# A change to a kernel

A Trainium2 kernel in Tile for eight cores. Each change is traced through the code before it is run; then its result is given, and at the end why.

## The inputs

From the reference program:

~~~python
D_MODEL = 2048
BATCH = 1
SEQ = 256
DEPTH = 1
ATTN_WIDTH = D_MODEL // 2
CONV_WIDTH = D_MODEL - ATTN_WIDTH
HEAD_DIM = 128
N_HEADS = ATTN_WIDTH // HEAD_DIM
IN_COLS = 3 * ATTN_WIDTH + 2 * CONV_WIDTH
BLOCK = 256
TOP_BLOCKS = 3
Q_CHUNK = 16
CONV_K = 31
N_BUCKETS = 32
MAX_DISTANCE = 128
N_GROUPS = 4
EXPERTS_PER_GROUP = 8
N_EXPERTS = N_GROUPS * EXPERTS_PER_GROUP
EXPERT_TOP_K = 2
D_EXPERT = 256
PLE_DIM = 256
ALPHA = (2 * DEPTH) ** 0.25
BETA = (8 * DEPTH) ** -0.25
LN_EPS = 1e-5
kernel_name = "hymba_moba_conformer_hmoe_deepnorm"
_drawn_inputs = setup_float32
def setup_float32(seed: int = 0) -> dict:
    key = jax.random.key(0)
    ks = jax.random.split(key, 24)
    f32 = jnp.float32
    nrm = lambda k, shape, s: jax.random.normal(k, shape, f32) * s
    return {
        "x": nrm(ks[0], (BATCH, SEQ, D_MODEL), 1.0),
        "p": nrm(ks[1], (DEPTH, BATCH, SEQ, PLE_DIM), 1.0),
        "w_in": nrm(ks[2], (DEPTH, D_MODEL, IN_COLS), D_MODEL ** -0.5),
        "conv_w": nrm(ks[3], (DEPTH, CONV_K, CONV_WIDTH), CONV_K ** -0.5),
        "conv_b": nrm(ks[4], (DEPTH, CONV_WIDTH), 0.02),
        "conv_ln_g": 1.0 + nrm(ks[5], (DEPTH, CONV_WIDTH), 0.02),
        "conv_ln_b": nrm(ks[6], (DEPTH, CONV_WIDTH), 0.02),
        "w_out": nrm(ks[7], (DEPTH, ATTN_WIDTH + CONV_WIDTH, D_MODEL), BETA * D_MODEL ** -0.5),
        "rel_bias": nrm(ks[8], (N_BUCKETS, N_HEADS), 0.5),
        "ln1_g": 1.0 + nrm(ks[9], (DEPTH, D_MODEL), 0.02),
        "ln1_b": nrm(ks[10], (DEPTH, D_MODEL), 0.02),
        "router_g_w": nrm(ks[11], (DEPTH, D_MODEL, N_GROUPS), D_MODEL ** -0.5),
        "router_g_b": nrm(ks[12], (DEPTH, N_GROUPS), 0.01),
        "router_e_w": nrm(ks[13], (DEPTH, D_MODEL, N_EXPERTS), D_MODEL ** -0.5),
        "router_e_b": nrm(ks[14], (DEPTH, N_EXPERTS), 0.01),
        "expert_w_gu": nrm(ks[15], (DEPTH, N_EXPERTS, D_MODEL, 2 * D_EXPERT), D_MODEL ** -0.5),
        "expert_w_down": nrm(ks[16], (DEPTH, N_EXPERTS, D_EXPERT, D_MODEL), BETA * D_EXPERT ** -0.5),
        "ln2_g": 1.0 + nrm(ks[17], (DEPTH, D_MODEL), 0.02),
        "ln2_b": nrm(ks[18], (DEPTH, D_MODEL), 0.02),
        "ple_w": nrm(ks[19], (DEPTH, PLE_DIM, D_MODEL), 0.5 * PLE_DIM ** -0.5),
        "ple_gate_w": nrm(ks[20], (DEPTH, D_MODEL, D_MODEL), D_MODEL ** -0.5),
    }
def setup_float32(seed=0):
    import zlib
    import numpy as np
    out = dict(_drawn_inputs(seed))
    spreads = {}
    factors = {'conv_b': 3.532,
     'conv_ln_g': 6.003,
     'conv_ln_b': 5.896,
     'router_g_b': 6.491,
     'router_e_b': 5.383,
     'ln2_g': 2.909,
     'ln2_b': 2.928}
    for name, (base, spread) in spreads.items():
        noise = np.random.default_rng([zlib.crc32(name.encode()), seed]).standard_normal(out[name].shape)
        drawn = base * np.exp(spread * noise) if base else spread * noise
        out[name] = __import__('jax').numpy.asarray(drawn.astype(out[name].dtype))
    for name, factor in factors.items():
        out[name] = (out[name] * factor).astype(out[name].dtype)
    return out
def setup_inputs():
    return {k: jnp.asarray(v).astype(jnp.bfloat16) for k, v in setup_float32(0).items()}
~~~

## The kernel

This version passes the check below.

~~~python
import math
import numpy as np
from concourse import mybir
import concourse.bass as bass
BF = mybir.dt.bfloat16
F32 = mybir.dt.float32
I32 = mybir.dt.int32
ALU = mybir.AluOpType
ACT = mybir.ActivationFunctionType
AX = mybir.AxisListType.X
MESH = ("core_a", "core_b", "hbm")
GROUPS = [list(range(8))]
ALPHA = 2.0 ** 0.25
EPS = 1e-5
NEG = -1e30
CAP = 64
def input_shard_spec():
    return {
        "conv_w": (None, None, MESH),
        "conv_b": (None, MESH),
        "conv_ln_g": (None, MESH),
        "conv_ln_b": (None, MESH),
        "rel_bias": (None, MESH),
        "expert_w_gu": (None, MESH, None, None),
        "expert_w_down": (None, MESH, None, None),
        "ple_w": (None, None, MESH),
        "ple_gate_w": (None, None, MESH),
    }
def _bucket_onehot():
    n_b, max_d = 32, 128
    x = np.arange(384)
    r = 255 - x
    n = np.maximum(r, 0)
    half = n_b // 2
    nf = np.maximum(n, half).astype(np.float32)
    large = half + (np.log(nf / np.float32(half)) / np.float32(math.log(max_d / half)) * np.float32(n_b - half)).astype(np.int32)
    large = np.minimum(large, n_b - 1)
    b = np.where(n < half, n, large)
    oh = np.zeros((33, 384), np.float32)
    for i in range(384):
        if r[i] >= 0:
            oh[b[i], i] = 1.0
        else:
            oh[32, i] = 1.0
    return oh
def kernel(tc, ins, outs):
    nc = tc.nc
    V, S, T, G = nc.vector, nc.scalar, nc.tensor, nc.gpsimd
    onehot_dram = nc.inline_tensor(_bucket_onehot(), name="bucket_onehot")
    scratch = nc.dram_tensor("rv_scratch", [512], BF)
    sync_dep = mybir.DependencyInfo(mybir.DependencyClass.Sync, mybir.DependencyReason.DATA)
    def send(cc, k, out, in_, **pattern):
        inc = cc.remote_dma_broadcast_einops(out, in_, remote_sem=cc.sems[k], **pattern)
        cc.wait_inc(cc.sems[k], inc, acquire=[out])
    with (
        tc.sbuf_pool(name="w", bufs=1) as wp,
        tc.sbuf_pool(name="c", bufs=1) as cp,
        tc.sbuf_pool(name="a", bufs=1) as ap,
        tc.sbuf_pool(name="t", bufs=4) as tp_,
        tc.sbuf_pool(name="b", bufs=5) as bp,
        tc.psum_pool(name="ps_mm", bufs=4) as pmm,
        tc.psum_pool(name="ps_sm", bufs=2) as psm,
        tc.psum_pool(name="ps_tp", bufs=2) as ptp,
    ):
        pid = nc.sync.partition_id()
        def rstd_of(mean, msq, n, nm):
            v = ap.tile([128, n], F32, name=nm + "_v")
            V.tensor_tensor(v[:], mean, mean, op=ALU.mult)
            V.tensor_tensor(v[:], msq, v[:], op=ALU.subtract)
            V.tensor_scalar(v[:], v[:], 0.0, EPS, op0=ALU.max, op1=ALU.add)
            y = ap.tile([128, n], I32, name=nm + "_y")
            V.tensor_scalar(y[:], v[:].bitcast(I32), 1, None, op0=ALU.arith_shift_right)
            V.tensor_scalar(y[:], y[:], -1, 0x5F3759DF, op0=ALU.mult, op1=ALU.add)
            V.tensor_scalar(v[:], v[:], -0.5, None, op0=ALU.mult)
            t = ap.tile([128, n], F32, name=nm + "_t")
            r = ap.tile([128, n], F32, name=nm + "_r")
            cur = y[:].bitcast(F32)
            for _ in range(3):
                V.tensor_tensor(t[:], cur, cur, op=ALU.mult)
                V.tensor_tensor(t[:], t[:], v[:], op=ALU.mult)
                V.scalar_tensor_tensor(r[:], t[:], 1.5, cur, op0=ALU.add, op1=ALU.mult)
                cur = r[:]
            return r
        diag = bp.tile([128, 31, 128], BF, name="diag", tag="big")
        x = bp.tile([128, 2, 2048], BF, name="x", tag="big")
        for c in range(4):
            nc.sync.dma_start(
                out=x[:, :, c * 512:(c + 1) * 512],
                in_=ins["x"][0, :, c * 512:(c + 1) * 512].rearrange("(i p) f -> p i f", p=128),
            )
        wi = wp.tile([128, 5, 16, 128], BF, name="wi", tag="wi")
        for j in (4, 3, 0, 1, 2):
            nc.sync.dma_start(
                out=wi[:, j],
                in_=ins["w_in"][0, :, bass.ds(pid * 128 + j * 1024, 128)].rearrange("(k p) c -> p k c", p=128),
            )
        cstk = cp.tile([34, 128], BF, name="cstk")
        S.dma_start(out=cstk[0:31, :], in_=ins["conv_w"][0])
        S.dma_start(out=cstk[31:32, :], in_=ins["conv_b"][:, :])
        S.dma_start(out=cstk[32:33, :], in_=ins["conv_ln_g"][:, :])
        S.dma_start(out=cstk[33:34, :], in_=ins["conv_ln_b"][:, :])
        relb = cp.tile([33, 1], BF, name="relb")
        V.memset(relb[:], NEG)
        S.dma_start(out=relb[0:32, :], in_=ins["rel_bias"][:, :])
        oh_f = cp.tile([33, 384], F32, name="oh_f")
        S.dma_start(out=oh_f[:], in_=onehot_dram[:])
        wo = wp.tile([128, 2, 2048], BF, name="wo", tag="wo")
        for r in (1, 0):
            nc.sync.dma_start(out=wo[:, r, :], in_=ins["w_out"][0, bass.ds(pid * 128 + r * 1024, 128), :])
        xown = ap.tile([128, 2, 256], BF, name="xown")
        for i in range(2):
            nc.sync.dma_start(
                out=xown[:, i, :],
                in_=ins["x"][0, bass.ds(pid * 16 + i * 128, 16), :].rearrange("a (q n) -> q a n", q=8),
            )
        lnp = {}
        def load_ln(nm):
            t = cp.tile([128, 256], BF, name=nm + "_t")
            src = ins[nm][0]
            nc.sync.dma_start(out=t[:], in_=bass.AP(tensor=src.tensor, offset=src.offset, ap=[[256, 8], [0, 16], [1, 256]]))
            lnp[nm] = t
        load_ln("ln1_g")
        load_ln("ln1_b")
        wrg = cp.tile([128, 8, 8], BF, name="wrg")
        nc.sync.dma_start(out=wrg[:], in_=ins["router_g_w"][0].rearrange("(q f h) e -> f q (h e)", q=8, h=2))
        wre = cp.tile([128, 8, 64], BF, name="wre")
        nc.sync.dma_start(out=wre[:], in_=ins["router_e_w"][0].rearrange("(q f h) e -> f q (h e)", q=8, h=2))
        rb = cp.tile([32, 36], BF, name="rb")
        nc.sync.dma_start(out=rb[:, 0:4], in_=ins["router_g_b"][0].partition_broadcast(32))
        nc.sync.dma_start(out=rb[:, 4:36], in_=ins["router_e_b"][0].partition_broadcast(32))
        paced = []
        def stream(out, in_, depth=3):
            d = nc.sync.dma_start(out=out, in_=in_)
            if len(paced) >= depth:
                tc.add_manual_dep(d.ins, paced[-depth].ins.name, sync_dep, reason="pace the weight stream")
            paced.append(d)
            return d
        wgu = []
        def load_gu(j):
            g = wp.tile([128, 16, 512], BF, name=f"wgu{j}", tag="wi" if j == 3 else f"wgu{j}")
            src = ins["expert_w_gu"][0, j].rearrange("(k p) c -> p k c", p=128)
            for k in range(8):
                stream(g[:, k * 2:(k + 1) * 2, :], src[:, k * 2:(k + 1) * 2, :])
            wgu.append(g)
        for j in range(3):
            load_gu(j)
        idb = cp.tile([128, 128], BF, name="idb")
        G.memset(idb[:], 1.0)
        G.affine_select(out=idb[:], in_=idb[:], pattern=[[-1, 128]], compare_op=ALU.is_equal, fill=0.0, base=0, channel_multiplier=1)
        idf = cp.tile([128, 128], F32, name="idf")
        V.tensor_copy(idf[:], idb[:])
        flip = cp.tile([128, 128], BF, name="flip")
        G.memset(flip[:], 1.0)
        G.affine_select(out=flip[:], in_=flip[:], pattern=[[1, 128]], compare_op=ALU.is_equal, fill=0.0, base=-127, channel_multiplier=1)
        upper = cp.tile([128, 128], BF, name="upper")
        G.memset(upper[:], 1.0)
        G.affine_select(out=upper[:], in_=upper[:], pattern=[[1, 128]], compare_op=ALU.is_gt, fill=0.0, base=0, channel_multiplier=-1)
        ones_b = cp.tile([128, 128], BF, name="ones_b")
        G.memset(ones_b[:], 1.0)
        ft = cp.tile([16, 8, 16], BF, name="ft")
        G.memset(ft[:], 1.0)
        G.affine_select(out=ft[:], in_=ft[:], pattern=[[0, 8], [1, 16]], compare_op=ALU.is_equal, fill=0.0, base=0, channel_multiplier=-1)
        ones_f = cp.tile([128, 1], F32, name="ones_f")
        G.memset(ones_f[:], 1.0)
        ones128 = cp.tile([128, 128], F32, name="ones128")
        G.memset(ones128[:], 1.0)
        mean8 = cp.tile([8, 128], F32, name="mean8")
        G.memset(mean8[:], 1.0 / 1024.0)
        iota_i = cp.tile([128, CAP], I32, name="iota_i")
        G.iota(iota_i[:], pattern=[[1, CAP]], base=0, channel_multiplier=0)
        iota_f = cp.tile([128, CAP], F32, name="iota_f")
        G.tensor_copy(iota_f[:], iota_i[:])
        oh_b = cp.tile([33, 384], BF, name="oh_b")
        G.tensor_copy(oh_b[:], oh_f[:])
        cps = ptp.tile([128, 128], BF, name="tp")
        T.transpose(cps[:, 0:34], cstk[:], idb[0:34, 0:34])
        cpar = cp.tile([128, 34], F32, name="cpar")
        V.tensor_copy(cpar[:], cps[:, 0:34])
        cparh = cp.tile([128, 34], F32, name="cparh")
        V.tensor_scalar(cparh[:], cpar[:], 0.5, None, op0=ALU.mult)
        for k in range(31):
            V.tensor_scalar(diag[:, k, :], idb[:], cparh[:, k:k + 1], None, op0=ALU.mult)
        bps = psm.tile([128, 512], F32, name="sm")
        T.matmul(bps[0:1, 0:384], relb[:], oh_b[:], start=True, stop=True)
        rv = cp.tile([1, 384], BF, name="rv")
        S.copy(rv[:], bps[0:1, 0:384])
        S.dma_start(out=scratch[0:384].unsqueeze(0), in_=rv[:])
        hank = cp.tile([128, 256], BF, name="hank")
        sc = scratch[0:256]
        S.dma_start(out=hank[:], in_=bass.AP(tensor=sc.tensor, offset=sc.offset, ap=[[1, 128], [1, 256]]))
        xT = bp.tile([128, 16, 256], BF, name="xT", tag="big")
        for c in range(4):
            tp = ptp.tile([128, 4, 256], BF, name="tp")
            for kk in range(4):
                for i in range(2):
                    k = c * 4 + kk
                    T.transpose(tp[:, kk, i * 128:(i + 1) * 128], x[:, i, k * 128:(k + 1) * 128], idb[:])
            (V.tensor_copy if c % 2 == 0 else S.copy)(xT[:, c * 4:(c + 1) * 4, :], tp[:])
        st_r = ap.tile([8, 512], F32, name="st_r")
        cw = ap.tile([128, 2, 4], F32, name="cw")
        mixr = bp.tile([128, 8, 512], BF, name="mixr", tag="big")
        H = bp.tile([128, 8, 2, 256], BF, name="H", tag="big")
        with tc.collective(replica_groups=GROUPS, shared_outs=[st_r[:], mixr[:], H[:], cw[:]], sems=4) as ca:
            def projT(j):
                ps = pmm.tile([128, 512], F32, name="mm")
                for k in range(16):
                    T.matmul(ps[:, 0:256], wi[:, j, k, :], xT[:, k, :], start=k == 0, stop=k == 15)
                return ps
            gps = projT(4)
            th = tp_.tile([128, 256], F32, name="th", tag="t1k")
            S.activation(th[:], gps[:, 0:256], ACT.Tanh, scale=0.5)
            aps = projT(3)
            upad = ap.tile([128, 288], BF, name="upad")
            V.memset(upad[:, 0:30], 0.0)
            V.scalar_tensor_tensor(upad[:, 30:286], th[:], 1.0, aps[:, 0:256], op0=ALU.add, op1=ALU.mult)
            qps = projT(0)
            qT = ap.tile([128, 256], BF, name="qT")
            S.activation(qT[:], qps[:, 0:256], ACT.Copy, scale=128.0 ** -0.5)
            kps = projT(1)
            kT = ap.tile([128, 256], BF, name="kT")
            V.tensor_copy(kT[:], kps[:, 0:256])
            yps = pmm.tile([128, 512], F32, name="mm")
            for k in range(31):
                T.matmul(yps[:, 0:256], diag[:, k, :], upad[:, k:k + 256], start=k == 0, stop=k == 30)
            yq = tp_.tile([128, 2, 256], F32, name="yq", tag="t2k")
            S.activation(yq[:, 0, :], yps[:, 0:256], ACT.Identity, bias=cpar[:, 31:32])
            S.activation(yq[:, 1, :], yps[:, 0:256], ACT.Square, bias=cpar[:, 31:32])
            stp = psm.tile([128, 512], F32, name="sm")
            T.matmul(stp[0:1, :], ones_f[:], yq[:].rearrange("p a b -> p (a b)"), start=True, stop=True)
            st_s = tp_.tile([1, 512], F32, name="st_s", tag="t2k")
            V.tensor_copy(st_s[:], stp[0:1, :])
            send(ca, 0, st_r[:], st_s[:], repeat="R p f -> S (R p) f")
            vps = pmm.tile([128, 512], F32, name="mm")
            for i in range(2):
                for k in range(16):
                    T.matmul(vps[:, i * 128:(i + 1) * 128], xT[:, k, i * 128:(i + 1) * 128], wi[:, 2, k, :], start=k == 0, stop=k == 15)
            vt = ap.tile([128, 2, 128], BF, name="vt")
            V.tensor_copy(vt[:].rearrange("p a b -> p (a b)"), vps[:, 0:256])
            probs = ap.tile([128, 2, 256], BF, name="probs")
            for i in range(2):
                w = 128 * (i + 1)
                sp = pmm.tile([128, 512], F32, name="mm")
                T.matmul(sp[:, 0:w], qT[:, i * 128:(i + 1) * 128], kT[:, 0:w], start=True, stop=False)
                T.matmul(sp[:, 0:w], flip[:], hank[:, 128 * (1 - i):128 * (1 - i) + w], start=False, stop=True)
                mx = ap.tile([128, 1], F32, name=f"mx{i}")
                V.tensor_reduce(mx[:], sp[:, 0:w], axis=AX, op=ALU.max, negate=True)
                pe = tp_.tile([128, 256], F32, name=f"pe{i}", tag="t1k")
                sm = ap.tile([128, 1], F32, name=f"smx{i}")
                S.activation(pe[:, 0:w], sp[:, 0:w], ACT.Exp, bias=mx[:], accum_out=sm[:])
                rs = ap.tile([128, 1], F32, name=f"rs{i}")
                V.reciprocal(rs[:], sm[:])
                V.tensor_scalar(probs[:, i, 0:w], pe[:, 0:w], rs[:], None, op0=ALU.mult)
            ptt = ptp.tile([128, 3, 128], BF, name="tp")
            for n, (i, jt) in enumerate(((0, 0), (1, 0), (1, 1))):
                T.transpose(ptt[:, n, :], probs[:, i, jt * 128:(jt + 1) * 128], idb[:])
            pTt = ap.tile([128, 3, 128], BF, name="pTt")
            V.tensor_copy(pTt[:], ptt[:])
            ops_ = pmm.tile([128, 512], F32, name="mm")
            T.matmul(ops_[:, 0:128], vt[:, 0, :], pTt[:, 0, :], start=True, stop=True)
            T.matmul(ops_[:, 128:256], vt[:, 0, :], pTt[:, 1, :], start=True, stop=False)
            T.matmul(ops_[:, 128:256], vt[:, 1, :], pTt[:, 2, :], start=False, stop=True)
            catT = ap.tile([128, 2, 256], BF, name="catT")
            V.tensor_copy(catT[:, 0, :], ops_[:, 0:256])
            stb = psm.tile([128, 512], F32, name="sm")
            for i in range(2):
                for c in range(2):
                    T.matmul(stb[:, i * 2 + c:i * 2 + c + 1], st_r[:, c * 256 + i * 128:c * 256 + (i + 1) * 128], mean8[:, 0:1], start=True, stop=True)
            cst = ap.tile([128, 2, 2], F32, name="cst")
            V.tensor_copy(cst[:].rearrange("p i c -> p (i c)"), stb[:, 0:4])
            crs = rstd_of(cst[:, :, 0], cst[:, :, 1], 2, "cv")
            dg = tp_.tile([128, 2, 2, 128], F32, name="dg", tag="t2k")
            bst = psm.tile([128, 512], F32, name="sm")
            for i in range(2):
                V.tensor_scalar(dg[:, 0, i, :], idf[:], cst[:, i, 0:1], None, op0=ALU.mult)
                V.tensor_scalar(dg[:, 1, i, :], idf[:], crs[:, i:i + 1], None, op0=ALU.mult)
            T.matmul(bst[:], ones128[:], dg[:].rearrange("p c i t -> p (c i t)"), start=True, stop=True)
            yc = tp_.tile([128, 256], F32, name="yc", tag="t1k")
            V.tensor_tensor(yc[:], yq[:, 0, :], bst[:, 0:256], op=ALU.subtract)
            V.tensor_tensor(yc[:], yc[:], bst[:, 256:512], op=ALU.mult)
            V.tensor_scalar(yc[:], yc[:], cparh[:, 32:33], cparh[:, 33:34], op0=ALU.mult, op1=ALU.add)
            yt = tp_.tile([128, 256], F32, name="yt", tag="t1k")
            S.activation(yt[:], yc[:], ACT.Tanh)
            V.scalar_tensor_tensor(catT[:, 1, :], yt[:], 1.0, yc[:], op0=ALU.add, op1=ALU.mult)
            mixs = bp.tile([128, 8, 2, 256], BF, name="mixs", tag="big")
            n_ev = 0
            for i in range(2):
                for nb in range(4):
                    ps = pmm.tile([128, 512], F32, name="mm")
                    for r in range(2):
                        T.matmul(ps[:], catT[:, r, i * 128:(i + 1) * 128], wo[:, r, nb * 512:(nb + 1) * 512], start=r == 0, stop=r == 1)
                    (V.tensor_copy if n_ev % 2 == 0 else S.copy)(mixs[:, nb * 2:nb * 2 + 2, i, :], ps[:].rearrange("p (q n) -> p q n", q=2))
                    n_ev += 1
            load_gu(3)
            wdn = wp.tile([128, 8, 2048], BF, name="wdn")
            srd = ins["expert_w_down"][0].rearrange("j (k p) c -> p (j k) c", p=128)
            for nb in range(4):
                for jp in range(4):
                    stream(wdn[:, jp * 2:jp * 2 + 2, nb * 512:(nb + 1) * 512], srd[:, jp * 2:jp * 2 + 2, nb * 512:(nb + 1) * 512])
            send(ca, 1, mixr[:], mixs[:].rearrange("p q i n -> p q (i n)"), rearrange="R (S a) q f -> S (q a) R f", sizes={"a": 16, "q": 8})
            bps_ = psm.tile([128, 512], F32, name="sm")
            T.matmul(bps_[:, 0:128], ft[:].rearrange("p q a -> p (q a)"), ft[:].rearrange("p q a -> p (q a)"), start=True, stop=True)
            blk = cp.tile([128, 128], F32, name="blk")
            V.tensor_scalar(blk[:], bps_[:, 0:128], 1.0 / 2048.0, None, op0=ALU.mult)
            def layer_norm(i, recv, resid, g, b, nm, hh, hb):
                ps = pmm.tile([128, 512], F32, name="mm")
                for r in range(8):
                    T.matmul(ps[:, 0:256], idb[:], recv[:, r, i * 256:(i + 1) * 256], start=r == 0, stop=r == 7)
                nm = nm + str(i)
                st = ap.tile([128, 2], F32, name=nm + "st")
                z = tp_.tile([128, 256], F32, name=nm + "z", tag="t1k")
                V.scalar_tensor_tensor(z[:], resid[:, i, :], ALPHA, ps[:, 0:256], op0=ALU.mult, op1=ALU.add, accum_out=st[:, 0:1])
                sq = tp_.tile([128, 256], F32, name=nm + "sq", tag="t1k")
                S.activation(sq[:], z[:], ACT.Square, accum_out=st[:, 1:2])
                sps = psm.tile([128, 512], F32, name="sm")
                T.matmul(sps[:, 0:2], blk[:], st[:], start=True, stop=True)
                ms = ap.tile([128, 2], F32, name=nm + "ms")
                V.tensor_copy(ms[:], sps[:, 0:2])
                r = rstd_of(ms[:, 0:1], ms[:, 1:2], 1, nm)
                V.tensor_scalar(z[:], z[:], ms[:, 0:1], r[:], op0=ALU.subtract, op1=ALU.mult)
                V.tensor_tensor(z[:], z[:], g[:], op=ALU.mult)
                V.tensor_tensor(hb[:, i, :], z[:], b[:], op=ALU.add)
                if hh is not None:
                    V.tensor_tensor(hh[:, i, :], z[:], b[:], op=ALU.add)
            h = ap.tile([128, 2, 256], F32, name="h")
            hb = ap.tile([128, 2, 256], BF, name="hb")
            for i in range(2):
                layer_norm(i, mixr, xown, lnp["ln1_g"], lnp["ln1_b"], "l1", h, hb)
            send(ca, 2, H[:].rearrange("p q i n -> p q (i n)"), hb[:].rearrange("p i n -> p (i n)"), repeat="R (q a) f -> S (R a) q f", sizes={"a": 16, "q": 8})
            hps = psm.tile([128, 512], F32, name="sm")
            for i in range(2):
                for hf in range(2):
                    c = hf * 2 + i
                    T.transpose(hps[:, c * 128:(c + 1) * 128], h[:, i, hf::2], idf[:])
            hT = tp_.tile([128, 2, 8, 2, 16], F32, name="hT", tag="t2k")
            for hf in range(2):
                S.copy(hT[:, hf].rearrange("p q i a -> p i q a"), hps[:, hf * 256:(hf + 1) * 256].rearrange("p (i q a) -> p i q a", i=2, q=8))
            wrf = cp.tile([128, 16, 36], F32, name="wrf")
            G.tensor_copy(wrf[:, :, 0:4], wrg[:].rearrange("p q (h e) -> p (q h) e", h=2))
            G.tensor_copy(wrf[:, :, 4:36], wre[:].rearrange("p q (h e) -> p (q h) e", h=2))
            lps = psm.tile([128, 512], F32, name="sm")
            for q in range(8):
                for hf in range(2):
                    T.matmul(lps[0:32, 0:36], hT[:, hf, q].rearrange("p i a -> p (i a)"), wrf[:, q * 2 + hf, :], start=q + hf == 0, stop=q + hf == 8)
            lg = ap.tile([32, 36], F32, name="lg")
            V.tensor_tensor(lg[:], lps[0:32, 0:36], rb[:], op=ALU.add)
            gm = ap.tile([32, 1], F32, name="gm")
            V.tensor_reduce(gm[:], lg[:, 0:4], axis=AX, op=ALU.max)
            ngm = ap.tile([32, 1], F32, name="ngm")
            V.tensor_scalar(ngm[:], gm[:], -1.0, None, op0=ALU.mult)
            eg = ap.tile([32, 4], F32, name="eg")
            sg = ap.tile([32, 1], F32, name="sg")
            S.activation(eg[:], lg[:, 0:4], ACT.Exp, bias=ngm[:], accum_out=sg[:])
            gneg = ap.tile([32, 4], F32, name="gneg")
            V.tensor_scalar(gneg[:], lg[:, 0:4], gm[:], NEG, op0=ALU.is_lt, op1=ALU.mult)
            le = ap.tile([32, 4, 8], F32, name="le")
            V.tensor_tensor(le[:], lg[:, 4:36].rearrange("p (g e) -> p g e", g=4), gneg[:].unsqueeze(2).broadcast_to([32, 4, 8]), op=ALU.add)
            le2 = le[:].rearrange("p g e -> p (g e)")
            t8 = ap.tile([32, 8], F32, name="t8")
            V.max(t8[:], le2)
            dd = ap.tile([32, 1], F32, name="dd")
            V.tensor_tensor(dd[:], t8[:, 1:2], t8[:, 0:1], op=ALU.subtract)
            ee = ap.tile([32, 1], F32, name="ee")
            S.activation(ee[:], dd[:], ACT.Exp)
            den = ap.tile([32, 1], F32, name="den")
            V.scalar_tensor_tensor(den[:], ee[:], 1.0, sg[:], op0=ALU.add, op1=ALU.mult)
            w12 = ap.tile([32, 2], F32, name="w12")
            V.reciprocal(w12[:, 0:1], den[:])
            V.tensor_tensor(w12[:, 1:2], w12[:, 0:1], ee[:], op=ALU.mult)
            c1 = ap.tile([32, 32], F32, name="c1")
            V.tensor_scalar(c1[:], le2, t8[:, 0:1], w12[:, 0:1], op0=ALU.is_equal, op1=ALU.mult)
            c2 = ap.tile([32, 32], F32, name="c2")
            V.tensor_scalar(c2[:], le2, t8[:, 1:2], w12[:, 1:2], op0=ALU.is_equal, op1=ALU.mult)
            V.tensor_tensor(c1[:], c1[:], c2[:], op=ALU.add)
            send(ca, 3, cw[:], c1[:], rearrange="R (i a) (S j) -> S (R a) i j", sizes={"i": 2, "a": 16, "j": 4})
        msk = ap.tile([128, 2, 4], BF, name="msk")
        V.tensor_scalar(msk[:], cw[:], 0.0, None, op0=ALU.is_gt)
        cps2 = psm.tile([128, 512], F32, name="sm")
        T.matmul(cps2[:, 0:4], upper[:], msk[:, 0, :], start=True, stop=True)
        T.matmul(cps2[:, 4:8], upper[:], msk[:, 1, :], start=True, stop=False)
        T.matmul(cps2[:, 4:8], ones_b[:], msk[:, 0, :], start=False, stop=True)
        pos = ap.tile([128, 8], F32, name="pos")
        V.scalar_tensor_tensor(pos[:], cps2[:, 0:8], 1.0, msk[:].rearrange("p i j -> p (i j)"), op0=ALU.add, op1=ALU.mult)
        V.tensor_scalar(pos[:], pos[:], -1.0, None, op0=ALU.add)
        P = ap.tile([128, 8, CAP], BF, name="P")
        V.tensor_tensor(P[:], pos[:].unsqueeze(2).broadcast_to([128, 8, CAP]), iota_f[:].unsqueeze(1).broadcast_to([128, 8, CAP]), op=ALU.is_equal)
        PW = ap.tile([128, 8, CAP], F32, name="PW")
        V.tensor_tensor(PW[:], P[:], cw[:].rearrange("p i j -> p (i j)").unsqueeze(2).broadcast_to([128, 8, CAP]), op=ALU.mult)
        def Pi(t, i, st):
            return t[:, i * 4 + st * 2:i * 4 + st * 2 + 2, :].rearrange("p j s -> p (j s)")
        def Pall(t, i):
            return t[:, i * 4:(i + 1) * 4, :].rearrange("p j s -> p (j s)")
        xg = bp.tile([128, 16, 256], BF, name="xg", tag="big")
        for kb in range(8):
            ps = pmm.tile([128, 512], F32, name="mm")
            for kk in range(2):
                k = kb * 2 + kk
                for i in range(2):
                    T.matmul(ps[:, kk * 256:(kk + 1) * 256], H[:, k // 2, i, (k % 2) * 128:(k % 2 + 1) * 128], Pall(P, i), start=i == 0, stop=i == 1)
            (V.tensor_copy if kb % 2 == 0 else S.copy)(xg[:, kb * 2:(kb + 1) * 2, :].rearrange("p k s -> p (k s)"), ps[:])
        wps = psm.tile([128, 512], F32, name="sm")
        for st in range(2):
            for i in range(2):
                T.matmul(wps[:, st:st + 1], Pi(PW, i, st), ones_f[:], start=i == 0, stop=i == 1)
        wslot = ap.tile([128, 2], F32, name="wslot")
        V.tensor_scalar(wslot[:], wps[:, 0:2], 0.5, None, op0=ALU.mult)
        tps = ptp.tile([128, 4, 128], BF, name="tp")
        for st in range(2):
            for i in range(2):
                T.transpose(tps[:, st * 2 + i, :], Pi(P, i, st), idb[:])
        PT = ap.tile([128, 4, 128], BF, name="PT")
        V.tensor_copy(PT[:], tps[:])
        yb = bp.tile([128, 2, 4, 512], BF, name="yb", tag="big")
        fs = bp.tile([128, 8, 2, 256], BF, name="fs", tag="big")
        acts = []
        for j in range(4):
            gp = psm.tile([128, 4, CAP], F32, name="sm")
            for ft_ in range(4):
                for k in range(16):
                    T.matmul(gp[:, ft_, :], wgu[j][:, k, ft_ * 128:(ft_ + 1) * 128], xg[:, k, j * CAP:(j + 1) * CAP], start=k == 0, stop=k == 15)
            ath = ap.tile([128, 2, CAP], F32, name=f"ath{j}")
            S.activation(ath[:], gp[:, 0:2, :], ACT.Tanh, scale=0.5)
            av = ap.tile([128, 2, CAP], F32, name=f"av{j}")
            V.scalar_tensor_tensor(av[:], ath[:], 1.0, gp[:, 0:2, :], op0=ALU.add, op1=ALU.mult)
            at = ap.tile([128, 2, CAP], BF, name=f"at{j}")
            V.tensor_tensor(at[:], av[:], gp[:, 2:4, :], op=ALU.mult)
            acts.append(at)
        fr = bp.tile([128, 8, 512], BF, name="fr", tag="big")
        gT = bp.tile([128, 2, 8, 256], BF, name="gT", tag="big")
        h2c = ap.tile([128, 2, 256], BF, name="h2c")
        of = bp.tile([128, 2, 8, 256], BF, name="of", tag="big")
        with tc.collective(replica_groups=GROUPS, shared_outs=[fr[:], gT[:], h2c[:], of[:]], sems=9) as cb:
            for nb in range(4):
                for st in range(2):
                    ps = pmm.tile([128, 512], F32, name="mm")
                    for jj in range(2):
                        j = st * 2 + jj
                        for k in range(2):
                            T.matmul(ps[jj * CAP:(jj + 1) * CAP, :], acts[j][:, k, :], wdn[:, j * 2 + k, nb * 512:(nb + 1) * 512], start=k == 0, stop=k == 1, tile_position=(0, jj * CAP))
                    if st == 0:
                        V.tensor_scalar(yb[:, st, nb, :], ps[:], wslot[:, st:st + 1], None, op0=ALU.mult)
                    else:
                        S.activation(yb[:, st, nb, :], ps[:], ACT.Copy, scale=wslot[:, st:st + 1])
                for i in range(2):
                    ps = pmm.tile([128, 512], F32, name="mm")
                    for st in range(2):
                        T.matmul(ps[:], PT[:, st * 2 + i, :], yb[:, st, nb, :], start=st == 0, stop=st == 1)
                    (V.tensor_copy if i == 0 else S.copy)(fs[:, nb * 2:nb * 2 + 2, i, :], ps[:].rearrange("p (q n) -> p q n", q=2))
                send(cb, nb, fr[nb * 32:(nb + 1) * 32], fs[:, nb * 2:nb * 2 + 2].rearrange("p q i n -> p q (i n)"), rearrange="R (S a) q f -> S (q a) R f", sizes={"a": 16, "q": 2})
            load_ln("ln2_g")
            load_ln("ln2_b")
            wg = wp.tile([128, 16, 256], BF, name="wg", tag="wo")
            srg = ins["ple_gate_w"][0].rearrange("(k p) c -> p k c", p=128)
            for k in range(4):
                stream(wg[:, k * 4:(k + 1) * 4, :], srg[:, k * 4:(k + 1) * 4, :])
            wple = wp.tile([128, 2, 256], BF, name="wple")
            nc.sync.dma_start(out=wple[:], in_=ins["ple_w"][0].rearrange("(k p) c -> p k c", p=128))
            pt_in = ap.tile([128, 2, 256], BF, name="pt_in")
            nc.sync.dma_start(out=pt_in[:], in_=ins["p"][0, 0].rearrange("(i p) f -> p i f", p=128))
            h2b = ap.tile([128, 2, 256], BF, name="h2b")
            h2T = ap.tile([128, 2, 16, 2, 8], BF, name="h2T")
            for i in range(2):
                layer_norm(i, fr, h, lnp["ln2_g"], lnp["ln2_b"], "l2", None, h2b)
                tp2 = ptp.tile([128, 2, 128], BF, name="tp")
                for hf in range(2):
                    T.transpose(tp2[:, hf, :], h2b[:, i, hf * 128:(hf + 1) * 128], idb[:])
                V.tensor_copy(h2T[:, i].rearrange("p a h q -> p h q a"), tp2[:].rearrange("p h (q a) -> p h q a", q=8))
                send(cb, 4 + i, gT[:, i], h2T[:, i].rearrange("p a h q -> p (a h q)"), repeat="R p f -> S p R f")
            send(cb, 6, h2c[:].rearrange("p i n -> p (i n)"), h2b[:].rearrange("p i n -> p (i n)"), rearrange="R (S a) f -> S (R a) f", sizes={"a": 16})
            pT = ap.tile([128, 2, 256], BF, name="pT")
            pps = ptp.tile([128, 2, 256], BF, name="tp")
            for i in range(2):
                for k in range(2):
                    T.transpose(pps[:, k, i * 128:(i + 1) * 128], pt_in[:, i, k * 128:(k + 1) * 128], idb[:])
            S.copy(pT[:], pps[:])
            pwp = psm.tile([128, 512], F32, name="sm")
            for i in range(2):
                for k in range(2):
                    T.matmul(pwp[:, i * 256:(i + 1) * 256], pT[:, k, i * 128:(i + 1) * 128], wple[:, k, :], start=k == 0, stop=k == 1)
            pw = tp_.tile([128, 2, 256], F32, name="pw", tag="t2k")
            S.activation(pw[:].rearrange("p i n -> p (i n)"), pwp[:], ACT.Copy, scale=0.5)
            osb = ap.tile([128, 2, 256], BF, name="osb")
            for i in range(2):
                gv = gT[:, i].rearrange("p r (a h q) -> p (r a) h q", h=2, q=8)
                ps = pmm.tile([128, 512], F32, name="mm")
                for k in range(16):
                    T.matmul(ps[:, 0:256], gv[:, :, k % 2, k // 2], wg[:, k, :], start=k == 0, stop=k == 15)
                tg = tp_.tile([128, 256], F32, name=f"tg{i}", tag="t1k")
                S.activation(tg[:], ps[:, 0:256], ACT.Tanh, scale=0.5)
                V.scalar_tensor_tensor(tg[:], tg[:], 1.0, pw[:, i, :], op0=ALU.add, op1=ALU.mult)
                V.tensor_tensor(osb[:, i, :], tg[:], h2c[:, i, :], op=ALU.add)
                send(cb, 7 + i, of[:, i], osb[:, i, :], repeat="R p n -> S p R n")
                nc.sync.dma_start(out=outs[0][0, i * 128:(i + 1) * 128, :], in_=of[:, i].rearrange("p r n -> p (r n)"))
~~~

## The check

Each version is built for the chip and then run in the instruction-level simulator with its race detector on. The run must end, and the outputs must be finite and agree with the reference within bounds. A version can fail by a data race, a semaphore race, a deadlock, NaN or inf, wrong values, a read of memory that it has not written, or a refusal by the build. The simulator fills memory that was never written with NaN and refuses most reads of bytes that still belong to an earlier tile. Tile gives a tile its slot at its first write; tiles of one tag take their slots in the order in which the code first writes them, while other ready work may be reordered; a deadlock over slots is found when the kernel is built.

## Change 1, to the kernel above

~~~diff
--- before.py
+++ after.py
@@ -83,6 +83,23 @@
             return r
         diag = bp.tile([128, 31, 128], BF, name="diag", tag="big")
         x = bp.tile([128, 2, 2048], BF, name="x", tag="big")
+        paced = []
+        def stream(out, in_, depth=3):
+            d = nc.sync.dma_start(out=out, in_=in_)
+            if len(paced) >= depth:
+                tc.add_manual_dep(d.ins, paced[-depth].ins.name, sync_dep, reason="pace the weight stream")
+            paced.append(d)
+            return d
+        relb = cp.tile([33, 1], BF, name="relb")
+        V.memset(relb[:], NEG)
+        S.dma_start(out=relb[0:32, :], in_=ins["rel_bias"][:, :])
+        oh_f = cp.tile([33, 384], F32, name="oh_f")
+        S.dma_start(out=oh_f[:], in_=onehot_dram[:])
+        cstk = cp.tile([34, 128], BF, name="cstk")
+        S.dma_start(out=cstk[0:31, :], in_=ins["conv_w"][0])
+        S.dma_start(out=cstk[31:32, :], in_=ins["conv_b"][:, :])
+        S.dma_start(out=cstk[32:33, :], in_=ins["conv_ln_g"][:, :])
+        S.dma_start(out=cstk[33:34, :], in_=ins["conv_ln_b"][:, :])
         for c in range(4):
             nc.sync.dma_start(
                 out=x[:, :, c * 512:(c + 1) * 512],
@@ -90,23 +107,12 @@
             )
         wi = wp.tile([128, 5, 16, 128], BF, name="wi", tag="wi")
         for j in (4, 3, 0, 1, 2):
-            nc.sync.dma_start(
-                out=wi[:, j],
-                in_=ins["w_in"][0, :, bass.ds(pid * 128 + j * 1024, 128)].rearrange("(k p) c -> p k c", p=128),
-            )
-        cstk = cp.tile([34, 128], BF, name="cstk")
-        S.dma_start(out=cstk[0:31, :], in_=ins["conv_w"][0])
-        S.dma_start(out=cstk[31:32, :], in_=ins["conv_b"][:, :])
-        S.dma_start(out=cstk[32:33, :], in_=ins["conv_ln_g"][:, :])
-        S.dma_start(out=cstk[33:34, :], in_=ins["conv_ln_b"][:, :])
-        relb = cp.tile([33, 1], BF, name="relb")
-        V.memset(relb[:], NEG)
-        S.dma_start(out=relb[0:32, :], in_=ins["rel_bias"][:, :])
-        oh_f = cp.tile([33, 384], F32, name="oh_f")
-        S.dma_start(out=oh_f[:], in_=onehot_dram[:])
+            src = ins["w_in"][0, :, bass.ds(pid * 128 + j * 1024, 128)].rearrange("(k p) c -> p k c", p=128)
+            for kh in range(2):
+                stream(wi[:, j, kh * 8:kh * 8 + 8], src[:, kh * 8:kh * 8 + 8])
         wo = wp.tile([128, 2, 2048], BF, name="wo", tag="wo")
         for r in (1, 0):
-            nc.sync.dma_start(out=wo[:, r, :], in_=ins["w_out"][0, bass.ds(pid * 128 + r * 1024, 128), :])
+            stream(wo[:, r, :], ins["w_out"][0, bass.ds(pid * 128 + r * 1024, 128), :])
         xown = ap.tile([128, 2, 256], BF, name="xown")
         for i in range(2):
             nc.sync.dma_start(
@@ -128,13 +134,6 @@
         rb = cp.tile([32, 36], BF, name="rb")
         nc.sync.dma_start(out=rb[:, 0:4], in_=ins["router_g_b"][0].partition_broadcast(32))
         nc.sync.dma_start(out=rb[:, 4:36], in_=ins["router_e_b"][0].partition_broadcast(32))
-        paced = []
-        def stream(out, in_, depth=3):
-            d = nc.sync.dma_start(out=out, in_=in_)
-            if len(paced) >= depth:
-                tc.add_manual_dep(d.ins, paced[-depth].ins.name, sync_dep, reason="pace the weight stream")
-            paced.append(d)
-            return d
         wgu = []
         def load_gu(j):
             g = wp.tile([128, 16, 512], BF, name=f"wgu{j}", tag="wi" if j == 3 else f"wgu{j}")
@@ -178,16 +177,16 @@
         V.tensor_copy(cpar[:], cps[:, 0:34])
         cparh = cp.tile([128, 34], F32, name="cparh")
         V.tensor_scalar(cparh[:], cpar[:], 0.5, None, op0=ALU.mult)
-        for k in range(31):
-            V.tensor_scalar(diag[:, k, :], idb[:], cparh[:, k:k + 1], None, op0=ALU.mult)
+        for k in range(20):
+            G.tensor_scalar(diag[:, k, :], idb[:], cparh[:, k:k + 1], None, op0=ALU.mult)
         bps = psm.tile([128, 512], F32, name="sm")
         T.matmul(bps[0:1, 0:384], relb[:], oh_b[:], start=True, stop=True)
         rv = cp.tile([1, 384], BF, name="rv")
-        S.copy(rv[:], bps[0:1, 0:384])
-        S.dma_start(out=scratch[0:384].unsqueeze(0), in_=rv[:])
+        V.tensor_copy(rv[:], bps[0:1, 0:384])
+        nc.sync.dma_start(out=scratch[0:384].unsqueeze(0), in_=rv[:])
         hank = cp.tile([128, 256], BF, name="hank")
         sc = scratch[0:256]
-        S.dma_start(out=hank[:], in_=bass.AP(tensor=sc.tensor, offset=sc.offset, ap=[[1, 128], [1, 256]]))
+        nc.sync.dma_start(out=hank[:], in_=bass.AP(tensor=sc.tensor, offset=sc.offset, ap=[[1, 128], [1, 256]]))
         xT = bp.tile([128, 16, 256], BF, name="xT", tag="big")
         for c in range(4):
             tp = ptp.tile([128, 4, 256], BF, name="tp")
@@ -201,6 +200,8 @@
         mixr = bp.tile([128, 8, 512], BF, name="mixr", tag="big")
         H = bp.tile([128, 8, 2, 256], BF, name="H", tag="big")
         with tc.collective(replica_groups=GROUPS, shared_outs=[st_r[:], mixr[:], H[:], cw[:]], sems=4) as ca:
+            for k in range(20, 31):
+                V.tensor_scalar(diag[:, k, :], idb[:], cparh[:, k:k + 1], None, op0=ALU.mult)
             def projT(j):
                 ps = pmm.tile([128, 512], F32, name="mm")
                 for k in range(16):
@@ -301,46 +302,55 @@
             T.matmul(bps_[:, 0:128], ft[:].rearrange("p q a -> p (q a)"), ft[:].rearrange("p q a -> p (q a)"), start=True, stop=True)
             blk = cp.tile([128, 128], F32, name="blk")
             V.tensor_scalar(blk[:], bps_[:, 0:128], 1.0 / 2048.0, None, op0=ALU.mult)
-            def layer_norm(i, recv, resid, g, b, nm, hh, hb):
+            def stats_of(recv, resid, nm):
                 ps = pmm.tile([128, 512], F32, name="mm")
                 for r in range(8):
-                    T.matmul(ps[:, 0:256], idb[:], recv[:, r, i * 256:(i + 1) * 256], start=r == 0, stop=r == 7)
-                nm = nm + str(i)
-                st = ap.tile([128, 2], F32, name=nm + "st")
-                z = tp_.tile([128, 256], F32, name=nm + "z", tag="t1k")
-                V.scalar_tensor_tensor(z[:], resid[:, i, :], ALPHA, ps[:, 0:256], op0=ALU.mult, op1=ALU.add, accum_out=st[:, 0:1])
-                sq = tp_.tile([128, 256], F32, name=nm + "sq", tag="t1k")
-                S.activation(sq[:], z[:], ACT.Square, accum_out=st[:, 1:2])
+                    T.matmul(ps[:], idb[:], recv[:, r, :], start=r == 0, stop=r == 7)
+                st = ap.tile([128, 4], F32, name=nm + "st")
+                z = tp_.tile([128, 2, 256], F32, name=nm + "z", tag="t2k")
+                sq = tp_.tile([128, 2, 256], F32, name=nm + "sq", tag="t2k")
+                for i in range(2):
+                    V.scalar_tensor_tensor(z[:, i, :], resid[:, i, :], ALPHA, ps[:, i * 256:(i + 1) * 256], op0=ALU.mult, op1=ALU.add, accum_out=st[:, i:i + 1])
+                    S.activation(sq[:, i, :], z[:, i, :], ACT.Square, accum_out=st[:, 2 + i:3 + i])
                 sps = psm.tile([128, 512], F32, name="sm")
-                T.matmul(sps[:, 0:2], blk[:], st[:], start=True, stop=True)
-                ms = ap.tile([128, 2], F32, name=nm + "ms")
-                V.tensor_copy(ms[:], sps[:, 0:2])
-                r = rstd_of(ms[:, 0:1], ms[:, 1:2], 1, nm)
-                V.tensor_scalar(z[:], z[:], ms[:, 0:1], r[:], op0=ALU.subtract, op1=ALU.mult)
-                V.tensor_tensor(z[:], z[:], g[:], op=ALU.mult)
-                V.tensor_tensor(hb[:, i, :], z[:], b[:], op=ALU.add)
-                if hh is not None:
-                    V.tensor_tensor(hh[:, i, :], z[:], b[:], op=ALU.add)
+                T.matmul(sps[:, 0:4], blk[:], st[:], start=True, stop=True)
+                ms = ap.tile([128, 4], F32, name=nm + "ms")
+                V.tensor_copy(ms[:], sps[:, 0:4])
+                return z, ms
             h = ap.tile([128, 2, 256], F32, name="h")
             hb = ap.tile([128, 2, 256], BF, name="hb")
-            for i in range(2):
-                layer_norm(i, mixr, xown, lnp["ln1_g"], lnp["ln1_b"], "l1", h, hb)
+            z1, ms1 = stats_of(mixr, xown, "l1")
+            r1 = rstd_of(ms1[:, 0:2], ms1[:, 2:4], 2, "l1")
+            for i in range(2):
+                V.tensor_scalar(z1[:, i, :], z1[:, i, :], ms1[:, i:i + 1], r1[:, i:i + 1], op0=ALU.subtract, op1=ALU.mult)
+                (V if i == 0 else G).tensor_tensor(z1[:, i, :], z1[:, i, :], lnp["ln1_g"][:], op=ALU.mult)
+                (V if i == 0 else G).tensor_tensor(hb[:, i, :], z1[:, i, :], lnp["ln1_b"][:], op=ALU.add)
+            hlo = ap.tile([128, 2, 256], BF, name="hlo")
+            for i in range(2):
+                V.tensor_tensor(h[:, i, :], z1[:, i, :], lnp["ln1_b"][:], op=ALU.add)
+                V.tensor_tensor(hlo[:, i, :], h[:, i, :], hb[:, i, :], op=ALU.subtract)
             send(ca, 2, H[:].rearrange("p q i n -> p q (i n)"), hb[:].rearrange("p i n -> p (i n)"), repeat="R (q a) f -> S (R a) q f", sizes={"a": 16, "q": 8})
-            hps = psm.tile([128, 512], F32, name="sm")
-            for i in range(2):
+            wrb = cp.tile([128, 16, 36], BF, name="wrb")
+            G.tensor_copy(wrb[:, :, 0:4], wrg[:].rearrange("p q (h e) -> p (q h) e", h=2))
+            G.tensor_copy(wrb[:, :, 4:36], wre[:].rearrange("p q (h e) -> p (q h) e", h=2))
+            hTs = []
+            for src, nm in ((hb, "hi"), (hlo, "lo")):
+                hps = ptp.tile([128, 512], BF, name="tp")
+                for i in range(2):
+                    for hf in range(2):
+                        c = hf * 2 + i
+                        T.transpose(hps[:, c * 128:(c + 1) * 128], src[:, i, hf::2], idb[:])
+                hT = ap.tile([128, 2, 8, 2, 16], BF, name="hT" + nm)
                 for hf in range(2):
-                    c = hf * 2 + i
-                    T.transpose(hps[:, c * 128:(c + 1) * 128], h[:, i, hf::2], idf[:])
-            hT = tp_.tile([128, 2, 8, 2, 16], F32, name="hT", tag="t2k")
-            for hf in range(2):
-                S.copy(hT[:, hf].rearrange("p q i a -> p i q a"), hps[:, hf * 256:(hf + 1) * 256].rearrange("p (i q a) -> p i q a", i=2, q=8))
-            wrf = cp.tile([128, 16, 36], F32, name="wrf")
-            G.tensor_copy(wrf[:, :, 0:4], wrg[:].rearrange("p q (h e) -> p (q h) e", h=2))
-            G.tensor_copy(wrf[:, :, 4:36], wre[:].rearrange("p q (h e) -> p (q h) e", h=2))
+                    (S.copy if hf == 0 else V.tensor_copy)(hT[:, hf].rearrange("p q i a -> p i q a"), hps[:, hf * 256:(hf + 1) * 256].rearrange("p (i q a) -> p i q a", i=2, q=8))
+                hTs.append(hT)
             lps = psm.tile([128, 512], F32, name="sm")
-            for q in range(8):
-                for hf in range(2):
-                    T.matmul(lps[0:32, 0:36], hT[:, hf, q].rearrange("p i a -> p (i a)"), wrf[:, q * 2 + hf, :], start=q + hf == 0, stop=q + hf == 8)
+            n_mm = 0
+            for hT in hTs:
+                for q in range(8):
+                    for hf in range(2):
+                        T.matmul(lps[0:32, 0:36], hT[:, hf, q].rearrange("p i a -> p (i a)"), wrb[:, q * 2 + hf, :], start=n_mm == 0, stop=n_mm == 31)
+                        n_mm += 1
             lg = ap.tile([32, 36], F32, name="lg")
             V.tensor_tensor(lg[:], lps[0:32, 0:36], rb[:], op=ALU.add)
             gm = ap.tile([32, 1], F32, name="gm")
@@ -357,10 +367,8 @@
             le2 = le[:].rearrange("p g e -> p (g e)")
             t8 = ap.tile([32, 8], F32, name="t8")
             V.max(t8[:], le2)
-            dd = ap.tile([32, 1], F32, name="dd")
-            V.tensor_tensor(dd[:], t8[:, 1:2], t8[:, 0:1], op=ALU.subtract)
             ee = ap.tile([32, 1], F32, name="ee")
-            S.activation(ee[:], dd[:], ACT.Exp)
+            S.activation(ee[:], t8[:, 0:1], ACT.Exp, scale=-1.0, bias=t8[:, 1:2])
             den = ap.tile([32, 1], F32, name="den")
             V.scalar_tensor_tensor(den[:], ee[:], 1.0, sg[:], op0=ALU.add, op1=ALU.mult)
             w12 = ap.tile([32, 2], F32, name="w12")
@@ -382,9 +390,10 @@
         V.scalar_tensor_tensor(pos[:], cps2[:, 0:8], 1.0, msk[:].rearrange("p i j -> p (i j)"), op0=ALU.add, op1=ALU.mult)
         V.tensor_scalar(pos[:], pos[:], -1.0, None, op0=ALU.add)
         P = ap.tile([128, 8, CAP], BF, name="P")
-        V.tensor_tensor(P[:], pos[:].unsqueeze(2).broadcast_to([128, 8, CAP]), iota_f[:].unsqueeze(1).broadcast_to([128, 8, CAP]), op=ALU.is_equal)
+        for i in range(2):
+            (V if i == 0 else G).tensor_tensor(P[:, i * 4:i * 4 + 4], pos[:, i * 4:i * 4 + 4].unsqueeze(2).broadcast_to([128, 4, CAP]), iota_f[:].unsqueeze(1).broadcast_to([128, 4, CAP]), op=ALU.is_equal)
         PW = ap.tile([128, 8, CAP], F32, name="PW")
-        V.tensor_tensor(PW[:], P[:], cw[:].rearrange("p i j -> p (i j)").unsqueeze(2).broadcast_to([128, 8, CAP]), op=ALU.mult)
+        G.tensor_tensor(PW[:], P[:], cw[:].rearrange("p i j -> p (i j)").unsqueeze(2).broadcast_to([128, 8, CAP]), op=ALU.mult)
         def Pi(t, i, st):
             return t[:, i * 4 + st * 2:i * 4 + st * 2 + 2, :].rearrange("p j s -> p (j s)")
         def Pall(t, i):
@@ -427,8 +436,9 @@
         fr = bp.tile([128, 8, 512], BF, name="fr", tag="big")
         gT = bp.tile([128, 2, 8, 256], BF, name="gT", tag="big")
         h2c = ap.tile([128, 2, 256], BF, name="h2c")
+        rst = ap.tile([128, 2], F32, name="rst")
         of = bp.tile([128, 2, 8, 256], BF, name="of", tag="big")
-        with tc.collective(replica_groups=GROUPS, shared_outs=[fr[:], gT[:], h2c[:], of[:]], sems=9) as cb:
+        with tc.collective(replica_groups=GROUPS, shared_outs=[fr[:], gT[:], h2c[:], of[:], rst[:]], sems=10) as cb:
             for nb in range(4):
                 for st in range(2):
                     ps = pmm.tile([128, 512], F32, name="mm")
@@ -456,15 +466,40 @@
             nc.sync.dma_start(out=wple[:], in_=ins["ple_w"][0].rearrange("(k p) c -> p k c", p=128))
             pt_in = ap.tile([128, 2, 256], BF, name="pt_in")
             nc.sync.dma_start(out=pt_in[:], in_=ins["p"][0, 0].rearrange("(i p) f -> p i f", p=128))
-            h2b = ap.tile([128, 2, 256], BF, name="h2b")
+            gst = ap.tile([32, 128], BF, name="gst")
+            nc.sync.dma_start(out=gst[0:16, :], in_=ins["ln2_g"][0].rearrange("(k p) -> k p", p=128))
+            nc.sync.dma_start(out=gst[16:32, :], in_=ins["ln2_b"][0].rearrange("(k p) -> k p", p=128))
+            gtp = ptp.tile([128, 32], BF, name="tp")
+            T.transpose(gtp[:], gst[:], idb[0:32, 0:32])
+            gcol = cp.tile([128, 32], F32, name="gcol")
+            V.tensor_copy(gcol[:], gtp[:])
+            cbp = psm.tile([128, 512], F32, name="sm")
+            for k in range(16):
+                bb = tp_.tile([128, 128], BF, name="bb", tag="bb")
+                G.tensor_scalar(bb[:], ones_b[:], gcol[:, 16 + k:17 + k], None, op0=ALU.mult)
+                T.matmul(cbp[:, 0:256], bb[:], wg[:, k, :], start=k == 0, stop=k == 15)
+            cbc = ap.tile([128, 256], F32, name="cbc")
+            S.copy(cbc[:], cbp[:, 0:256])
+            wgs = bp.tile([128, 16, 256], BF, name="wgs", tag="big")
+            for k in range(16):
+                G.tensor_scalar(wgs[:, k, :], wg[:, k, :], gcol[:, k:k + 1], None, op0=ALU.mult)
+            z2, ms2 = stats_of(fr, h, "l2")
+            zc = ap.tile([128, 2, 256], BF, name="zc")
             h2T = ap.tile([128, 2, 16, 2, 8], BF, name="h2T")
             for i in range(2):
-                layer_norm(i, fr, h, lnp["ln2_g"], lnp["ln2_b"], "l2", None, h2b)
+                V.tensor_scalar(zc[:, i, :], z2[:, i, :], ms2[:, i:i + 1], None, op0=ALU.subtract)
                 tp2 = ptp.tile([128, 2, 128], BF, name="tp")
                 for hf in range(2):
-                    T.transpose(tp2[:, hf, :], h2b[:, i, hf * 128:(hf + 1) * 128], idb[:])
-                V.tensor_copy(h2T[:, i].rearrange("p a h q -> p h q a"), tp2[:].rearrange("p h (q a) -> p h q a", q=8))
+                    T.transpose(tp2[:, hf, :], zc[:, i, hf * 128:(hf + 1) * 128], idb[:])
+                S.copy(h2T[:, i].rearrange("p a h q -> p h q a"), tp2[:].rearrange("p h (q a) -> p h q a", q=8))
                 send(cb, 4 + i, gT[:, i], h2T[:, i].rearrange("p a h q -> p (a h q)"), repeat="R p f -> S p R f")
+            r2 = rstd_of(ms2[:, 0:2], ms2[:, 2:4], 2, "l2")
+            send(cb, 9, rst[:], r2[0:16, :], repeat="R a i -> S (R a) i")
+            h2b = ap.tile([128, 2, 256], BF, name="h2b")
+            for i in range(2):
+                V.tensor_scalar(z2[:, i, :], z2[:, i, :], ms2[:, i:i + 1], r2[:, i:i + 1], op0=ALU.subtract, op1=ALU.mult)
+                V.tensor_tensor(z2[:, i, :], z2[:, i, :], lnp["ln2_g"][:], op=ALU.mult)
+                V.tensor_tensor(h2b[:, i, :], z2[:, i, :], lnp["ln2_b"][:], op=ALU.add)
             send(cb, 6, h2c[:].rearrange("p i n -> p (i n)"), h2b[:].rearrange("p i n -> p (i n)"), rearrange="R (S a) f -> S (R a) f", sizes={"a": 16})
             pT = ap.tile([128, 2, 256], BF, name="pT")
             pps = ptp.tile([128, 2, 256], BF, name="tp")
@@ -483,9 +518,10 @@
                 gv = gT[:, i].rearrange("p r (a h q) -> p (r a) h q", h=2, q=8)
                 ps = pmm.tile([128, 512], F32, name="mm")
                 for k in range(16):
-                    T.matmul(ps[:, 0:256], gv[:, :, k % 2, k // 2], wg[:, k, :], start=k == 0, stop=k == 15)
+                    T.matmul(ps[:, 0:256], gv[:, :, k % 2, k // 2], wgs[:, k, :], start=k == 0, stop=k == 15)
                 tg = tp_.tile([128, 256], F32, name=f"tg{i}", tag="t1k")
-                S.activation(tg[:], ps[:, 0:256], ACT.Tanh, scale=0.5)
+                V.scalar_tensor_tensor(tg[:], ps[:, 0:256], rst[:, i:i + 1], cbc[:], op0=ALU.mult, op1=ALU.add)
+                S.activation(tg[:], tg[:], ACT.Tanh, scale=0.5)
                 V.scalar_tensor_tensor(tg[:], tg[:], 1.0, pw[:, i, :], op0=ALU.add, op1=ALU.mult)
                 V.tensor_tensor(osb[:, i, :], tg[:], h2c[:, i, :], op=ALU.add)
                 send(cb, 7 + i, of[:, i], osb[:, i, :], repeat="R p n -> S p R n")
~~~

### Trace

1. Hunks in order.
 - `paced`/`stream` move up, and the `relb`, `oh_f` and `cstk` loads move ahead of `x`. `wi` is loaded in ten paced pieces and `wo` in two.
 - `diag` 0..19 go to GpSimd and 20..30 to Vector inside collective `ca`. `rv` is copied by Vector, and `scratch`/`hank` use the sync queue.
 - `layer_norm` becomes `stats_of` (512 columns, tag `t2k`). `hlo` is new, and the router runs in bf16 as high plus low parts.
 - `dd` is folded into an activation. `P` is split over two engines and `PW` goes to GpSimd.
 - Collective `cb` gains `rst` and a tenth semaphore. `gst`, `gcol`, `bb`, `cbc`, `wgs` (tag `big`) and `zc` are new, and the gate uses folded weights.

2. Streams. Trip j=4, kh=0 writes `wi[:, 4, 0:8]` and kh=1 writes `wi[:, 4, 8:16]`; the last trip is j=2, kh=1. All 80 blocks are covered. Can pacing form a cycle? The fourth piece depends on `paced[-3]`, always an earlier DMA on the same queue. The first `wgu0` piece depends on the last piece of `wi`, which waits for no compute. No cycle.

3. Moved small loads. `V.memset(relb[:], NEG)` still precedes the DMA into rows 0..31, so row 32 keeps NEG. `scratch` is written and then read on one queue; the skill's DMA page says a queue does not order two DMAs. Both accesses name the one DRAM tensor in code order, so the tracked read-after-write dependence has to order them, and the queue change takes nothing from it. `load_gu(3)`, which needs the slot of `wi`, is written after `hank`, and the readers of `wi` in the projections do not need `hank`. No loop there.

4. `diag`. `range(20)` and `range(20, 31)` cover 0..30, all before the convolution loop in code. GpSimd operands `idb`, `cparh` and `diag` are in SBUF. The slot is taken at GpSimd's first write, and `x` still has its own.

5. `stats_of`. `recv[:, r, :]` is 512 columns, so `ps[:]` is exactly one 2 KiB bank and eight matmuls form one group. `st` columns 0,1 hold sums and 2,3 sums of squares; all four are written before `blk` reads them. `rstd_of(ms1[:, 0:2], ms1[:, 2:4], 2, ...)` matches. Tag `t2k` has 4 slots, first written in the order `yq`, `st_s`, `dg`, `z1`, `sq`, `z2`, `sq`, `pw`. `z1` takes the fourth. The l1 `sq` needs one of `yq`, `st_s` and `dg` gone; the last read of `yq` is `yc`, before the mix. `z2` and the second `sq` follow released tiles, and `pw` needs the slot of `z1` or a `sq`, all done. No wait on a later reader.

6. LN1 tail. For i=1 GpSimd multiplies `z1` and adds into `hb`; Vector then reads `z1` for `h`. These are cross-engine dependences on named tiles. `hlo` is `h - hb`, so `hb + hlo` keeps about 16 mantissa bits. Router weights were already bf16, so `wrb` loses nothing. `hps` is bf16 in `ptp`, the same dtype as `hb` and `hlo`, as a transpose needs. `n_mm` runs 0..31; start falls at 0 and stop at 31 in the one bank of `lps`. The two copies out of `hps` are on Scalar and Vector in one bank; Tile serializes same-bank accesses of one tensor, which answers the skill's PSUM collision warning.

7. Gate exponent: `exp(-1 * t8[0] + t8[1])` is the old `exp(t8[1] - t8[0])`, at most 1. `P` halves 0:4 and 4:8 cover 8. `PW` reads both after they are written, and GpSimd meets no PSUM operand since `pos`, `iota_f` and `cw` are in SBUF. Each partition's data stays on its own Q7 core.

8. Fold of LN2. `gst` row k is gamma k*128+p and row 16+k is beta; the transpose gives `gcol[:, k]`. The gate logit is r * sum(zc * g * w) + sum(b * w). `wgs` carries g * w, `cbp` sums `bb` times `wg` so every output row holds the beta term, and `rst` supplies r. The index k maps to q=k//2, h=k%2 on both `gv` and `wg`. The extra bf16 rounding of `wgs` is of the size already present.

9. `rst`. Row q*16+a of `r2` is the same for every q, since `blk` sums over q, so `r2[0:16, :]` holds all 32 tokens, 16 in each column. `(R a)` gives 128 rows, matching `gv`'s `(r a)`. Is it read before arrival? `cc.wait_inc(..., acquire=[out])` names `rst`, and semaphore 9 exists with `sems=10`. No two sends share an index: 0..3, 4, 5, 9, 6, 7, 8.

10. `big`, 5 slots. `fr`, `gT`, `of`, `yb`, `fs` fill five, and `wgs` is a sixth. If shared outs hold slots from entry, `wgs` waits for `yb`, whose last readers are the nb=3 combine matmuls, which do not need `wgs`. If they are taken lazily, the order is `fr`, `wgs`, `gT`, `of`, and `gT` or `of` needs `yb` or `fs`, both finished earlier. Neither makes a cycle. `bb` has 4 slots: trip k=4 waits for matmul 0, which needs only `wg`; `wg` waits for `wo`, released after the mix.

11. Space, in bytes per partition with 32-byte rounding.
 - `w`: 20480 + 8192 + 49152 + 32768 + 1024 = 111616.
 - `b`: 40960.
 - `t`: 4096 + 8192 + 1024 = 13312.
 - `c`: 12640, with `wrb` 1152 and `gcol` 128.
 - `a`: 31808 for the larger tiles and 1728 for the small ones, 33536.
 The total is 212064 against 208 KiB = 212992. It fits with 928 bytes spare, though the skill's SBUF page gives that limit only as approximate. Any constants the builder reserves are not printed.

12. PSUM. `cbp` holds one `sm` slot until `S.copy`, then `sps` and `pwp` follow, so two slots suffice. `gtp` is one `tp` tile read at once by Vector. `V.scalar_tensor_tensor(tg[:], ps..., rst, cbc)` has one PSUM tensor input, as the page on PSUM allows.

13. Weighing. No ordering, index or value fault was found. The thin space margin is the main danger, as a build refusal; GpSimd's `is_equal` is a smaller one, on which the Trainium skill does not say. The riskiest new access is the gate's read of `rst`, closed by the `wait_inc` with `acquire=[out]`. The forecast is a pass.

Verdict before the run: it passes the check (chance of passing: 71 in 100).

### Result

The version was refused by the build.

~~~text
AssertionError: tensor_tensor on nc.gpsimd: is_equal with in0 dt.float32, in1 dt.float32 and out dt.bfloat16 has no Pool-engine datapath: with a floating-point out the Pool engine runs only pow, or add, subtract and mult on floating-point inputs (neuron-cc: NCC_IBIR766 "the Pool engine only supports pow/add/subtract/mult for float TensorTensor", or NCC_IXCG966 / NCC_IXCG083 when in0 is a 32- or 64-bit integer); use nc.vector.tensor_tensor
~~~

## Trying a fix

The message refuses a `tensor_tensor` on GpSimd: `is_equal` with both inputs float32 and a bfloat16 output. The change's line `(V if i == 0 else G).tensor_tensor(P[:, i * 4:i * 4 + 4], ...)` brings it about. At i = 1 it picks GpSimd; `pos` and `iota_f` are the F32 inputs, and `P` is the BF output. Step 7 checked only memory and coverage, and step 13 named the comparison as a risk but left it open. For a floating-point output the message allows only pow, or add, subtract and mult on floating-point inputs. A repair can put that comparison on the Vector engine, as the message advises. The other new GpSimd arithmetic is `mult` or `add` on floating-point tiles, including `PW`, so it can stay. The halves of `P` can stay too.

~~~diff
--- before.py
+++ after.py
@@ -392,5 +392,5 @@
         P = ap.tile([128, 8, CAP], BF, name="P")
         for i in range(2):
-            (V if i == 0 else G).tensor_tensor(P[:, i * 4:i * 4 + 4], pos[:, i * 4:i * 4 + 4].unsqueeze(2).broadcast_to([128, 4, CAP]), iota_f[:].unsqueeze(1).broadcast_to([128, 4, CAP]), op=ALU.is_equal)
+            V.tensor_tensor(P[:, i * 4:i * 4 + 4], pos[:, i * 4:i * 4 + 4].unsqueeze(2).broadcast_to([128, 4, CAP]), iota_f[:].unsqueeze(1).broadcast_to([128, 4, CAP]), op=ALU.is_equal)
         PW = ap.tile([128, 8, CAP], F32, name="PW")
         G.tensor_tensor(PW[:], P[:], cw[:].rearrange("p i j -> p (i j)").unsqueeze(2).broadcast_to([128, 8, CAP]), op=ALU.mult)
~~~

Both comparisons now run on Vector, where the whole of `P` was compared before the change, so this refusal goes away. The halves still cover all 8 columns, and no tile, slot or semaphore is added. The refusal may have hidden a later fault: step 11 leaves only 928 bytes spare, and the new `wgs` is a sixth claim on the five `big` slots. Neither looks fatal by the code, so a pass is more likely than not. Chance of passing: 77 in 100.

The patched version passed the check.

The pass confirms that the comparison on `G` was the one refusal and that no second fault stood behind it in the check; the patched version was not run on a chip. The patch cures the fault. It gives up only the sharing of the `P` comparison with GpSimd. No other printed place needs mending. The try says that step 7 "checked only memory and coverage"; that step also checked order and the Q7 cores.

## Why change 1 failed

The deciding rule comes from the message: whether Pool can execute a `tensor_tensor` depends on the operation together with the dtypes of its inputs and its output. Operands in SBUF are not enough. Before the change one Vector instruction built the whole of `P`, which kept the comparison off Pool.

On a chip. The build refuses this version, so no program exists and nothing reaches a chip.

The trace in hindsight. Step 7 closed the split with "`P` halves 0:4 and 4:8 cover 8" and a check that GpSimd meets no PSUM operand. It tested indices, memory, order and Q7 partitions, but not whether Pool can execute the operation itself.

Step 13 did name "GpSimd's `is_equal`" as a smaller danger, then ranked it below space and forecast a pass. The two other `tensor_tensor` lines that can pick `G` in the LN1 tail and the `PW` line are a mult or an add. The `is_equal` in `G.affine_select` belongs to a different instruction. Neither kind vouched for this line.

Step 13 called the space margin the main danger. The patched version has the same tiles and builds, so that fear was no second fault.

To carry over. When a `tensor_tensor` moves from Vector to GpSimd, check the operation against the dtypes of both inputs and the output, besides the memory of the operands; a comparison such as `is_equal` with a floating-point output is refused there.
